# A change to a kernel

A Trainium2 kernel in raw Bass. Each change is traced through the code before it is run; then its result is given, and at the end why.

## The inputs

From the reference program:

~~~python
D_MODEL = 1024
BATCH = 1
SEQ = 256
DEPTH = 1
CHUNK = 64
CONV_A_GROUPS = 8
CONV_A_GROUP_DIM = D_MODEL // 16
CONV_A_DIM = CONV_A_GROUPS * CONV_A_GROUP_DIM
CONV_A_WIDTH = 3
DN_HEADS = 4
DN_HEAD_DIM = D_MODEL // 8
DN_DIM = DN_HEADS * DN_HEAD_DIM
DN_CONV_WIDTH = 4
MIX_DIM = CONV_A_DIM + DN_DIM
IN_PROJ_DIM = 3 * CONV_A_DIM + 4 * DN_DIM + 2 * DN_HEADS
N_GROUPS = 4
EXPERTS_PER_GROUP = 8
N_EXPERTS = N_GROUPS * EXPERTS_PER_GROUP
TOP_K = 2
EXPERT_FF = D_MODEL // 2
MOE_BLOCK = 128
EPS = 1e-6
DEPTH_2 = 2
N_EVEN = (DEPTH_2 + 1) // 2
N_ODD = DEPTH_2 // 2
RET_HEADS = 4
RET_DV = D_MODEL // 2 // RET_HEADS
RET_DK = RET_DV
ROPE_BASE = 10000.0
GLA_HEADS = 4
GLA_DV = D_MODEL // 2 // GLA_HEADS
GLA_DK = GLA_DV // 2
GLA_RANK = 16
GLA_TAU = 16.0
AB_IN = sum(AB_SIZES)
HGRN_DK = 128
HGRN_HEADS = D_MODEL // HGRN_DK
HGRN_DV = D_MODEL // HGRN_HEADS
C_IN = 4 * D_MODEL
D_FF = ((8 * D_MODEL // 3 + 255) // 256) * 256
N_EXPERTS_2 = 8
_drawn_inputs = setup_inputs
def setup_inputs(seed=0):
    out = dict(first_inputs(seed))
    for name, value in second_inputs(seed + 1).items():
        if name != "x":
            out[name + "_2"] = value
    return out
def setup_inputs(seed=0):
    import zlib
    import numpy as np
    out = dict(_drawn_inputs(seed))
    spreads = {}
    factors = {'norm_mix_g_2': 2.91,
     'norm_ffn_g_2': 9.13,
     'final_norm_g_2': 8.076,
     'gla_b_a2_2': 4.074,
     'ret_norm_g_2': 22.853,
     'gla_norm_g_2': 8.0,
     'hgrn_lb_logits_2': 8.0,
     'hgrn_norm_g_2': 30.417}
    for name, (base, spread) in spreads.items():
        noise = np.random.default_rng([zlib.crc32(name.encode()), seed]).standard_normal(out[name].shape)
        drawn = base * np.exp(spread * noise) if base else spread * noise
        out[name] = __import__('jax').numpy.asarray(drawn.astype(out[name].dtype))
    for name, factor in factors.items():
        out[name] = (out[name] * factor).astype(out[name].dtype)
    return out
~~~

## The kernel

This version passes the check below. Parts that the changes do not touch are left out, as marked.

~~~python
from contextlib import ExitStack
import concourse.bass as bass
from concourse import mybir
import numpy as np
F32 = mybir.dt.float32
F32R = mybir.dt.float32r
I32 = mybir.dt.int32
ALU = mybir.AluOpType
ACT = mybir.ActivationFunctionType
AX_X = mybir.AxisListType.X
EXP_LN = "natural_log_exp_and_others"
P = 128
T = 256
NT = T // P
D = 1024
KC = D // P
# ... lines 17 to 19 left out
HC = H4 * T
PIECE = 4096
HALF = PIECE // 2
SLOTS = 7
# ... lines 24 to 30 left out
TOKENS, HIS = 5, 6
# ... lines 32 to 39 left out
C_HALF = C_RETK + H4
C_FREQ = C_HALF + 2
# ... lines 42 to 50 left out
CONSTS = C_SMALL_END
# ... lines 52 to 74 left out
        both = p // (2 * s) == f // (2 * s)
# ... lines 76 to 95 left out
    def step(self):
        self.n += 1
        return self.sem, 1
    def name(self, what):
        assert (self.label, what) not in self.found, (self.label, what)
        self.found[self.label, what] = self.n
    def at(self, what):
        return self.sem, self.known[self.label, what] if self.known else 1
    def last(self, back=0):
        return self.sem, self.n - back
def program(nc, known, A):
    found = {}
    ctx = ExitStack()
    with ctx:
# ... lines 110 to 120 left out
        ring, ring_r = two_views("ring", [P, SLOTS, PIECE], [PIECE] * SLOTS)
        xT = sb("xT", [P, KC, T])
        hT, hT_r = two_views("hT", [P, KC, T], [KC * T])
        consts = sb("consts", [P, CONSTS])
# ... lines 125 to 132 left out
        psum = ctx.enter_context(nc.psum_tensor("psum", [P, 8, 512], F32))
# ... lines 134 to 136 left out
        before = consts[:, C_BEFORE:C_BEFORE + P]
        def level_mask(n):
            return consts[:, C_LEVEL + n * P:C_LEVEL + (n + 1) * P]
        def param(name, n=1, at=0):
            return small[:, SMALL[name] + at:SMALL[name] + at + n]
# ... lines 142 to 144 left out
        def carve_r(at, n):
            part = 0
            while at >= ARENA_CUTS[part]:
                at -= ARENA_CUTS[part]
                part += 1
            assert at + n <= ARENA_CUTS[part]
            return arena_r[part][:, at:at + n]
        def bank(b, n=1):
            return psum[:, b:b + n, :].rearrange("p b c -> p (b c)")
# ... lines 154 to 171 left out
        loaded_positions = sem("loaded_positions")
# ... lines 173 to 175 left out
        S = {s: steps(f"{s}_scalar") for s in stages}
        E = {s: steps(f"{s}_tensor") for s in stages}
        G = {s: steps(f"{s}_pool") for s in stages}
# ... lines 179 to 207 left out
        for half in range(2):
# ... lines 209 to 218 left out
        def slot_of(part, name):
            return order[part].index(name) % DENSE_SLOTS
# ... lines 221 to 247 left out
        a_pos = carve(tail_at + HC * 8, T).bitcast(I32)
# ... lines 249 to 253 left out
        def _(sp):
# ... lines 255 to 261 left out
            def send_part(part, pieces, wait_before=None, after_first=None):
                for n, (name, view) in enumerate(pieces):
                    if n == DENSE_SLOTS and after_first:
                        after_first()
                    if part == "one" and n == 1:
                        sp.dma_start(consts[:, :], A["consts"]).then_inc(loaded_consts, 16)
# ... lines 268 to 342 left out
            def positions():
                sp.wait_ge(moe_sems["moe1"]["spread_added"], trips1 * 8 + 5)
                sp.dma_start(a_pos, A["positions"]).then_inc(loaded_positions, 16)
# ... lines 346 to 360 left out
            for n, slot in enumerate(SLOT_ORDER):
                sp.wait_ge(*piece_used(last_in("two", slot) if slot < DENSE_SLOTS else "hg1"))
# ... lines 363 to 384 left out
            for half, name in enumerate(("h1", "h")):
                sp.wait_ge(*V["final"].at(name))
                ks = slice(4 * half, 4 * half + 4)
                sp.dma_start(A["out"][:, ks, :], hT[:, ks, :]).then_inc(out_written, 16)
            sp.wait_ge(out_written, 32)
        SQ = carve(0, KC * T)
        RSTD = carve(KC * T, T)
# ... lines 392 to 397 left out
        def norm_scalar(act, st, waits):
# ... lines 399 to 401 left out
            nc.scalar.activation(RSTD, bank(7)[:, 0:T], ACT.Ln, bias=eps_col, scale=1.0 / D).then_inc(*s.step())
            act.wait_ge(*s.last())
            nc.scalar.activation(RSTD, RSTD, ACT.Exp, scale=-0.5).then_inc(*s.step())
            s.name("n_rstd")
        def keep_warm(b, n):
            for _ in range(n):
                nc.tensor.matmul(bank(b)[:, 0:P], ones[:, :], ones[:, :], start=True, stop=True)
        def norm_tensor(pe, st, r, sq=SQ):
# ... lines 410 to 422 left out
        def normed(dve, st, after=lambda r: None):
            dve.wait_ge(*S[st].at("n_rstd"))
# ... lines 425 to 431 left out
        proj_count = [0]
# ... lines 433 to 438 left out
        w_hi = ring_r[HIS][:, :].rearrange("p (k n) -> p k n", n=512)
        def tokens_hi(act, st):
            for r in range(4):
                act.wait_ge(*V[st].at(f"h{r}"))
                nc.scalar.activation(quarter(tok[0], r), quarter(hT, r), ACT.Copy).then_inc(*S[st].step())
                S[st].name(f"tok_hi{r}")
# ... lines 445 to 454 left out
        TOK_NAMES, RAW_NAMES = ("tok_hi", "tok_lo"), ("raw_hi", "raw_lo")
        def raw_hi(act, st, raw, r):
            act.wait_ge(*V[st].at(f"gain{r}"))
            nc.scalar.activation(quarter(raw[0], r), quarter(hT, r), ACT.Copy).then_inc(*S[st].step())
            S[st].name(f"raw_hi{r}")
        def raw_lo(dve, st, raw, r):
            dve.wait_ge(*S[st].at(f"raw_hi{r}"))
            nc.vector.tensor_tensor(quarter(raw[1], r), quarter(hT, r), quarter(raw[0], r).bitcast(F32),
                                    ALU.subtract).then_inc(*V[st].step())
            V[st].name(f"raw_lo{r}")
        def first_product(pe, st, out, w, columns, done, tokens=tok, names=TOK_NAMES, middle=lambda: None):
            for n, c in enumerate(columns):
                for k in range(KC):
                    if n == 0 and k % 2 == 0:
                        pe.wait_ge(*S[st].at(f"{names[0]}{k // 2}"))
                    for m in range(2):
                        nc.tensor.matmul(out(n), w[m][:, k, c], tokens[0][:, k, :], start=(n == 0 and k == 0 and m == 0),
                                         stop=False, skip_group_check=True)
            middle()
            for n, c in enumerate(columns):
                for k in range(KC):
                    if n == 0 and k % 2 == 0:
                        pe.wait_ge(*V[st].at(f"{names[1]}{k // 2}"))
                    mm = nc.tensor.matmul(out(n), w[0][:, k, c], tokens[1][:, k, :], start=False, stop=(k == KC - 1),
                                          skip_group_check=True)
                done(n, mm)
        def weights_hi_of(act, st, part, name, quarters, before=None):
            _, landed_sem, value = piece(part, name)
            w = ring[:, slot_of(part, name), :].rearrange("p (k n) -> p k n", n=512)
            act.wait_ge(landed_sem, value)
            for q in quarters:
                if before is not None:
                    act.wait_ge(*E[st].at(f"{before}_q{q}"))
                c = slice(q * P, (q + 1) * P)
                nc.scalar.activation(w_hi[:, :, c], w[:, :, c], ACT.Copy).then_inc(*S[st].step())
                S[st].name(f"{name}_hi{q}")
        def weights_lo_of(eng, steps_of, st, part, name, quarters=range(4)):
            w = ring[:, slot_of(part, name), :].rearrange("p (k n) -> p k n", n=512)
            lo = ring_r[slot_of(part, name)][:, :].rearrange("p (k n) -> p k n", n=512)
            for q in quarters:
                eng.wait_ge(*S[st].at(f"{name}_hi{q}"))
                c = slice(q * P, (q + 1) * P)
# ... lines 497 to 503 stand in the diff
        def lo_ready(st, name, q):
            return (V if (name == "q" and q < 2 or st == "mix1" and (name == "z" or name == "a_b" and q >= 2)
                          or st in LO_VECTOR and name in LO_VECTOR[st]) else G)[st]\
                .at(f"{name}_lo{q}")
        def project_first(pe, st, part, name, between=lambda: None, tokens=tok, names=TOK_NAMES):
            lo = ring_r[slot_of(part, name)][:, :].rearrange("p (k n) -> p k n", n=512)
            b0 = 2 * (proj_count[0] % 2)
            proj_count[0] += 1
            for half in range(2):
                for q in (2 * half, 2 * half + 1):
                    pe.wait_ge(*lo_ready(st, name, q))
                def done(n, mm):
                    mm.then_inc(*E[st].step())
                    E[st].name(f"{name}_q{2 * half + n}")
                first_product(pe, st, lambda n: bank(b0 + half)[:, n * T:(n + 1) * T], (w_hi, lo),
                              [slice(q * P, (q + 1) * P) for q in (2 * half, 2 * half + 1)], done, tokens, names)
                E[st].name(f"{name}_{half}")
                if half == 0:
                    between()
        def project(pe, st, part, name, free, quarters=range(4), first=False):
            lo = ring_r[slot_of(part, name)][:, :].rearrange("p (k n) -> p k n", n=512)
            b0 = 2 * (proj_count[0] % 2)
            proj_count[0] += 3 in quarters
            for q in quarters:
# ... lines 528 to 544 left out
        def project_rows(pe, st, part, name, free, quarters=range(4)):
            lo = ring_r[slot_of(part, name)][:, :].rearrange("p (k n) -> p k n", n=512)
            b0 = 2 * (proj_count[0] % 2)
# ... lines 548 to 613 left out
        PROJ2 = ["bqk", "bv", "aq", "ak", "bg", "av", "ag", "out2_0", "out2_1"]
        PROJ3 = [f"h{w}{half}" for half in range(2) for w in "fqig"] + ["out3_0", "out3_1"]
        def free_by(st, names, name, marks):
            n = names.index(name)
            return (lambda half: []) if n < 2 else (lambda half: marks(names[n - 2], half))
# ... lines 619 to 644 left out
        def mixer1_tensor(pe):
# ... lines 646 to 655 left out
            tail = param("tail1", 64).rearrange("p (k n) -> p k n", n=8)
# ... lines 657 to 692 left out
            bv = ht(gcol["beta"])
# ... lines 694 to 733 left out
            for n in range(1, len(LEVELS)):
                mt = m1_mt[n % 2]
                pe.wait_ge(*G[st].at(f"MT{n}"))
# ... lines 737 to 815 left out
        def mixer1_scalar(act):
# ... lines 817 to 822 left out
            nc.scalar.activation(RSTD, bank(7)[:, 0:T], ACT.Ln, bias=eps_col, scale=1.0 / D).then_inc(*s.step())
            act.wait_ge(*s.last())
            nc.scalar.activation(RSTD, RSTD, ACT.Exp, scale=-0.5).then_inc(*s.step())
# ... lines 826 to 829 left out
            def gates():
                act.wait_ge(*v.at("logits"))
                nc.scalar.activation(gcol["t0"], gcol["beta"], ACT.Exp, scale=-1.0).then_inc(*s.step())
# ... lines 833 to 835 left out
                nc.scalar.activation(m1_g[:, 96:100], param("a_log", 4), ACT.Exp).then_inc(*s.step())
                s.name("gates")
            def keep(name, out, func=ACT.Copy, parts=range(2)):
                b0 = 2 * (PROJ1.index(name) % 2)
# ... lines 840 to 845 left out
            def two(ap, half):
# ... lines 847 to 874 left out
            for n, (w, out) in enumerate((("q", m1_AT), ("k", m1_X))):
# ... lines 876 to 878 left out
                nc.scalar.activation(out, out, ACT.Exp, scale=-0.5).then_inc(*s.step())
# ... lines 880 to 885 left out
            nc.scalar.activation(m1_ac, bank(2, 2), ACT.Ln, bias=eps_col, scale=1.0 / CH).then_inc(*s.step())
            s.name("ya_ln")
            act.wait_ge(*s.last())
            nc.scalar.activation(m1_ac, m1_ac, ACT.Exp, scale=-0.5).then_inc(*s.step())
# ... lines 890 to 892 left out
            nc.scalar.activation(m1_X, bank(4, 2), ACT.Copy).then_inc(*s.step())
# ... lines 894 to 907 left out
            nc.scalar.activation(m1_wT, bank(0, 2), ACT.Copy).then_inc(*s.step())
# ... lines 909 to 913 left out
            nc.scalar.activation(m1_X, bank(4, 2), ACT.Ln, bias=eps_col, scale=1.0 / P).then_inc(*s.step())
            act.wait_ge(*s.last())
            nc.scalar.activation(m1_X, m1_X, ACT.Exp, scale=-0.5).then_inc(*s.step())
# ... lines 917 to 935 left out
        def mixer1_vector(dve):
# ... lines 937 to 952 left out
            dve.wait_ge(*e.at("tail"))
# ... lines 954 to 963 left out
            nc.vector.tensor_scalar(gcol["t0"], gcol["t0"], 1e37, 1.0, ALU.min, ALU.add).then_inc(*v.step())
# ... lines 965 to 972 left out
            for n, w in enumerate("qkv"):
                for half in range(2):
                    dve.wait_ge(*s.at(f"{w}_{half}"))
                for tap in range(4):
                    for b in range(4):
# ... lines 978 to 983 left out
                        else:
                            dve.wait_ge(*v.last(3))
                            nc.vector.scalar_tensor_tensor(out, m1_convin[:, blk, tap:tap + T], wt, out,
                                                           ALU.mult, ALU.add).then_inc(*v.step())
# ... lines 988 to 1003 left out
            nc.vector.tensor_tensor(gcol["bg"], gcol["beta"], gcol["egc"], ALU.mult).then_inc(*v.step())
# ... lines 1005 to 1019 left out
            for tap in range(3):
                for b in range(4):
# ... lines 1022 to 1024 left out
                    else:
                        dve.wait_ge(*v.last(3))
                        nc.vector.scalar_tensor_tensor(y[:, b, :], m1_ahx[:, b, tap:tap + T], w, y[:, b, :],
                                                       ALU.mult, ALU.add).then_inc(*v.step())
# ... lines 1029 to 1176 left out
        def route_quarter(pe, m, r):
# ... lines 1178 to 1181 left out
            for k in (2 * r, 2 * r + 1):
                for t in range(NT):
                    mm = nc.tensor.matmul(bank(0)[:, t * 64:t * 64 + m.n_router], hT[:, k, t * P:(t + 1) * P],
                                          w[:, k, :], start=(k == 0 and t == 0), stop=(k == KC - 1),
                                          skip_group_check=True)
# ... lines 1187 to 1260 left out
            def do(ins):
                ins.then_inc(*v.step())
                dve.wait_ge(*v.last())
# ... lines 1264 to 1588 left out
            add_spread(n, lambda r: with_gain(dve, "mix2", n_gain, r, (sem_["spread_added"], n * 4 + r + 2)))
        MAIN, MORE = 64, 32
        TOGETHER = {0: (1, 2, 3), 3: (4, 5, 6)}
# ... lines 1592 to 1647 left out
        def moe2_tensor(pe):
# ... lines 1649 to 1671 left out
            def gather_group(i, parts):
                first = TOGETHER[i][0]
                pe.wait_ge(sem_["pick_ready"], 7 + group_of(first)[0])
                pe.wait_ge(*G[m.st].at("hrow_lo"))
                for r in parts:
                    if r == 3:
                        pe.wait_ge(sem_["gathered_kept"], gathered_at(first, 0))
# ... lines 1679 to 1686 left out
            def gate_or_up(i, what, b, ks):
                Q = BLOCKS2[b][1]
                b0 = 0 if what == "g" else 3
# ... lines 1690 to 1727 left out
            def hidden_transposed(i, b):
                Q = BLOCKS2[b][1]
                b0 = 3 if b == 0 else 0
# ... lines 1731 to 1736 left out
            def down(i, b, quarters):
# ... lines 1738 to 1740 left out
                for q in quarters:
# ... lines 1742 to 1745 left out
                    for c in range(n_c):
                        first, last = b == 0 and q == 0 and c == 0, b == 1 and q == 3 and c == n_c - 1
# ... lines 1748 to 1795 left out
            for w, first in (("shareT_done", 2), ("spread_done", 5), ("gathered", 5), ("hiddenT_done", 1)):
                pe.sem_inc(sem_[w], first)
# ... lines 1798 to 1807 left out
        def moe2_scalar(act):
# ... lines 1809 to 1819 left out
            def keep_gathered(i):
                C = slots_of(i)
                for r in range(2):
# ... lines 1823 to 1825 left out
                    nc.scalar.activation(kept, out, ACT.Copy).then_inc(sem_["gathered_kept"], 1)
# ... lines 1827 to 1831 left out
            def keep_hidden(i, b):
                Q = BLOCKS2[b][1]
                b0 = 3 if b == 0 else 0
# ... lines 1835 to 1856 left out
            for w, first in (("silu_done", 1), ("gathered_kept", 5), ("hiddenT_kept", 1)):
                act.sem_inc(sem_[w], first)
            keep_gathered(0)
            nc.scalar.activation(z_hrow[0], r_hrow, ACT.Copy).then_inc(*S[m.st].step())
            S[m.st].name("hrow_hi")
            return moe2_items(act, item)
        def moe2_pool(pool):
# ... lines 1864 to 1866 left out
            nc.gpsimd.tensor_tensor(z_hrow[1], r_hrow, z_hrow[0].bitcast(F32), ALU.subtract)\
                .then_inc(*G[m.st].step())
            G[m.st].name("hrow_lo")
        def moe2_vector(dve):
            m = M2
            sem_ = m.sem
            def pick_group(i):
                first = TOGETHER[i][0]
                if group_of(first)[0]:
                    dve.wait_ge(sem_["gathered"], gathered_at(first - 1, 3))
# ... lines 1877 to 1947 left out
            for w, first in (("share_ready", 2), ("hidden_done", 1), ("spread_added", 5), ("shareT_kept", 2)):
                dve.sem_inc(sem_[w], first)
# ... lines 1950 to 2036 left out
        def gated_scalar_rows(act, x):
            s = S[x.st]
            for b in range(x.N // 512):
                act.wait_ge(*E[x.st].at(f"{x.tag}kr{b}"))
                for half in range(2):
                    nc.scalar.activation(c_kd[half][:, b * 512:(b + 1) * 512], bank(bank_of("kr") + b), ACT.Copy,
                                         scale=consts[:, C_HALF + half:C_HALF + half + 1]).then_inc(*s.step())
# ... lines 2044 to 2102 left out
        def take_scores(dve, x, n):
            e, v = E[x.st], V[x.st]
            b0 = bank_of(f"r{n}")
            dve.wait_ge(*e.at(f"{x.tag}r{n}"))
            if n == 0:
                nc.vector.tensor_tensor(blocks(c_AT), blocks(bank(b0, 2)), spread(eye), ALU.mult).then_inc(*v.step())
# ... lines 2109 to 2116 left out
        def k_rows(pe, x, k, b0=4):
# ... lines 2118 to 2204 left out
        def attend_scalar(act, x):
            e, s, tag = E[x.st], S[x.st], x.tag
            for t in range(NT):
# ... lines 2208 to 2212 left out
                nc.scalar.activation(at, bank_heads(5 - t), ACT.Ln, bias=eps_col, scale=1.0 / P).then_inc(*s.step())
                act.wait_ge(*s.last())
                nc.scalar.activation(at, at, ACT.Exp, scale=-0.5).then_inc(*s.step())
                s.name(f"{tag}orstd{t}")
        def keep_banks(act, st, name, names, base, out, func=ACT.Copy, scale=1.0, parts=range(2)):
            e, s = E[st], S[st]
            b0 = 2 * ((base + names.index(name)) % 2)
            for half in parts:
                round_next(act, st, "two", names, name, half)
                act.wait_ge(*e.at(f"{name}_{half}"))
                nc.scalar.activation(out(half), bank(b0 + half), func, scale=scale).then_inc(*s.step())
# ... lines 2224 to 2226 left out
        B2 = len(PROJ1)
        a_q, a_k, a_v, a_gate, b_v, b_gate = (carve(tail_at + HC * n, HC) for n in range(6))
        b_q, b_k, b_g = (carve(tail_at + HC * 6 + 512 * n, 512) for n in range(3))
        a_cos, a_sin = (carve(tail_at + HC * 6 + 1536 + T * n, T) for n in range(2))
        a_ang, a_turn = (carve(tail_at + HC * 8 + T * n, T) for n in (1, 2))
# ... lines 2232 to 2240 stand in the diff
                for k in (2 * r, 2 * r + 1):
                    for t in range(NT):
                        at = k * T + t * P
                        mm = nc.tensor.matmul(bank(7)[:, 8 * t:8 * t + 8], SQ[:, at:at + P],
                                              n_weights[:, 8 * k:8 * k + 8], start=(k == 0 and t == 0),
# ... lines 2246 to 2252 stand in the diff
                    mm = nc.tensor.matmul(bank(5 - n)[:, t * P:(t + 1) * P],
                                          cols_[:, 8 * t:8 * t + 1].to_broadcast([P, P]), eye,
# ... lines 2255 to 2273 stand in the diff
                                          start=True, stop=True)
                mm.then_inc(*e.step())
                e.name(name)
            pe.wait_ge(*s.at("low"))
            for b in range(2):
                mm = nc.tensor.matmul(bank(7)[:, b * T:(b + 1) * T], param("gla_w", 256)[0:16, b * P:(b + 1) * P],
                                      b_low[0:16, :], start=True, stop=True)
            mm.then_inc(*e.step())
            e.name("z")
            proj("bv", rows_=True)
# ... lines 2284 to 2286 left out
            for name in ("aq", "ak", "bg"):
# ... lines 2288 to 2294 left out
            proj("av", (0, 1), True)
# ... lines 2296 to 2298 left out
            proj("av", (2, 3), True)
            pe.wait_ge(*v.at("k_rotated"))
            ag = ProjectionFill(proj, "ag")
            attend_tensor(pe, GLA, ag, (1, 1, 1, 0, 0))
            ag.fill(1)
# ... lines 2304 to 2306 left out
            out = OutProjection(pe, st, "two", "out2", y_cat, range(4, 8), [s.at("ag_0"), s.at("ag_1"), s.at("av_1")])
# ... lines 2308 to 2310 left out
            pe.wait_ge(*v.at("ataken"))
            attend_tensor(pe, RET, out, (1, 1, 1, 0, 1))
            out.finish(v.at("ay"), lambda r: norm_tensor(pe, "ffn", r))
        def mixer2_scalar(act, waits):
# ... lines 2315 to 2326 stand in the diff
            nc.scalar.activation(first.rearrange("p (t n) -> p t n", n=8)[:, :, 0:4], sums[:, :, 0:4], ACT.Ln,
                                 bias=eps_col, scale=1.0 / D).then_inc(*s.step())
            act.wait_ge(*s.last())
            nc.scalar.activation(second.rearrange("p (t n) -> p t n", n=8)[:, :, 0:4],
                                 first.rearrange("p (t n) -> p t n", n=8)[:, :, 0:4], ACT.Exp, scale=-1.0)\
                .then_inc(*s.step())
            s.name("n_first2")
            nc.scalar.activation(first.rearrange("p (t n) -> p t n", n=8)[:, :, 0:4],
                                 first.rearrange("p (t n) -> p t n", n=8)[:, :, 0:4], ACT.Exp, scale=-0.5)\
# ... lines 2336 to 2338 left out
            nc.scalar.activation(second.rearrange("p (t n) -> p t n", n=8)[:, :, 0:4],
                                 second.rearrange("p (t n) -> p t n", n=8)[:, :, 0:4], ACT.Ln, bias=eps_col,
                                 scale=1.0 / D).then_inc(*s.step())
            act.wait_ge(*s.last())
            nc.scalar.activation(second.rearrange("p (t n) -> p t n", n=8)[:, :, 0:4],
# ... lines 2344 to 2366 stand in the diff
            nc.scalar.activation(c_qt[:, 0:512], c_qt[:, 0:512], ACT.Ln, bias=1.0).then_inc(*s.step())
            s.name("softplus")
            keep("bv", halves(b_v))
            s.name("bv")
            n = 1
            for name, out, kw in (("aq", a_q, {}), ("ak", a_k, {"scale": float(P) ** -0.5}), ("bg", b_gate, {})):
# ... lines 2373 to 2382 left out
            keep("av", halves(a_v))
            s.name("av")
            keep("ag", halves(a_gate), parts=(0,))
            attend_scalar(act, GLA)
            keep("ag", halves(a_gate), parts=(1,))
            for b in range(2):
                act.wait_ge(*e.at(f"akr{b}"))
                for half in range(2):
                    for h in (2 * b, 2 * b + 1):
                        nc.scalar.activation(c_kd[half][:, h * T:(h + 1) * T],
                                             bank(4 + b)[:, (h % 2) * T:(h % 2 + 1) * T], ACT.Copy,
                                             scale=c_retk[:, half * 4 + h:half * 4 + h + 1]).then_inc(*s.step())
            s.name("akd")
            act.wait_ge(*s.at("ag_1"))
            nc.scalar.activation(a_gate, a_gate, ACT.Silu).then_inc(*s.step())
# ... lines 2398 to 2420 stand in the diff
                                        ALU.mult).then_inc(*v.step())
# ... lines 2422 to 2440 stand in the diff
                                               ALU.mult, ALU.mult).then_inc(*v.step())
            v.name("x")
            for half in range(2):
# ... lines 2444 to 2450 stand in the diff
                                           param("gla_b", 1, b), None, ALU.add))
            nc.vector.scalar_tensor_tensor(c_qt[:, 0:512], b_g, -1.0, b_g, ALU.mult, ALU.min).then_inc(*v.step())
            v.name("z")
            lo_on_vector(st, "bv", (2, 3))
            dve.wait_ge(*s.at("softplus"))
            do(nc.vector.scalar_tensor_tensor(b_g, b_g, 0.0, c_qt[:, 0:512], ALU.min, ALU.subtract))
# ... lines 2457 to 2463 stand in the diff
                    .then_inc(*v.step())
            v.name("bready")
            halves_lo = [(name, quarters) for name in ("aq", "ak", "bg", "av") for quarters in ((0, 1), (2, 3))]
            for n in range(NL + 1):
                gated_vector_round(dve, GLA, n, lambda: lo_on_vector(st, *halves_lo[n]))
            dve.wait_ge(*s.at("sincos"))
            turned = y_cat[:, 0:HC]
            for x, name in ((a_q, "q"), (a_k, "k")):
                dve.wait_ge(*e.at(f"rot{name}"))
                nc.vector.tensor_tensor(per_head(turned), per_head(bank(4, 2)), a_sin.unsqueeze(1).to_broadcast([P, H4, T]),
                                        ALU.mult).then_inc(*v.step())
                v.name(f"{name}_rotated")
                if name == "q":
                    lo_on_vector(st, *halves_lo[NL + 1])
                do(nc.vector.tensor_tensor(per_head(x), per_head(x), a_cos.unsqueeze(1).to_broadcast([P, H4, T]),
                                           ALU.mult))
                do(nc.vector.tensor_tensor(x, x, turned, ALU.add))
            v.name("rotated")
            ag_lo = ((0, 1), (2,), (3,))
            attend_vector(dve, GLA, lambda h, c: c_decay[:, (h // 2) * 4 + c:(h // 2) * 4 + c + 1],
                          between=lambda c: lo_on_vector(st, "ag", ag_lo[c]))
# ... lines 2485 to 2501 left out
        def cumulate(dve, x):
            v = V[x.st]
            for c in range(x.N // CH):
                g = x.g[:, c * CH:(c + 1) * CH]
                nc.vector.tensor_tensor_scan(g, ones[:, 0:CH], g, 0.0, ALU.mult, ALU.add).then_inc(*v.step())
# ... lines 2507 to 2517 left out
        def ffn_unit(n):
# ... lines 2519 to 2521 left out
            _, landed_sem, value = piece("two", name)
# ... lines 2523 to 2532 left out
        def ffn_tensor(pe):
            st = "ffn"
            e, s, v = E[st], S[st], V[st]
            def gate_first(n):
                _, lo, hi, _, name = ffn_unit(n)
# ... lines 2538 to 2544 left out
            def gate_or_up(n, a, c):
                if n == 0:
                    return gate_first(n)
                _, lo, hi, _, name = ffn_unit(n)
                tokens = tok if c else f_raw
# ... lines 2550 to 2559 left out
            def down(n, c):
                _, lo, hi, _, name = ffn_unit(n)
                pe.wait_ge(*v.at(f"hid_lo{c}"))
                if c == FFC - 1:
                    for d in range(KC):
                        x = slice(d * P, (d + 1) * P)
                        for f in range(2):
                            y = slice(f * T, (f + 1) * T)
                            mm = three(bank(4 + d // 2)[:, (d % 2) * T:(d % 2 + 1) * T], (hi[:, f, x], lo[:, f, x]),
                                       (f_hid_hi[c % 2][:, y], f_hid_lo[c % 2][:, y]), False, f == 1,
                                       skip_group_check=True)
# ... lines 2571 to 2597 left out
        def ffn_scalar(act):
            st = "ffn"
            e, s, v = E[st], S[st], V[st]
            def split(n):
# ... lines 2602 to 2605 left out
                nc.scalar.activation(hi, src, ACT.Copy).then_inc(*s.step())
                s.name(f"w_hi{n}")
            def hidden_hi(c):
# ... lines 2609 to 2611 left out
                nc.scalar.activation(f_hid_hi[c % 2], f_hid[c % 2], ACT.Copy).then_inc(*s.step())
# ... lines 2613 to 2627 left out
            act.wait_ge(*V["mix2"].at("ay"))
# ... lines 2629 to 2638 left out
            nc.scalar.activation(RSTD, bank(7)[:, 0:T], ACT.Ln, bias=eps_col, scale=1.0 / D).then_inc(*s.step())
            act.wait_ge(*s.last())
            nc.scalar.activation(RSTD, RSTD, ACT.Exp, scale=-0.5).then_inc(*s.step())
# ... lines 2642 to 2644 left out
        def ffn_weights_lo(dve, n):
            src, lo, hi, _, _ = ffn_unit(n)
            dve.wait_ge(*S["ffn"].at(f"w_hi{n}"))
            nc.vector.tensor_tensor(lo, src, hi.bitcast(F32), ALU.subtract).then_inc(*V["ffn"].step())
            V["ffn"].name(f"w_lo{n}")
        def ffn_vector(dve):
# ... lines 2651 to 2657 left out
            def scaled(out, in_):
                nc.vector.tensor_tensor(*(ap.rearrange("p (b t) -> p b t", t=T) for ap in (out, in_)),
                                        RSTD.unsqueeze(1).to_broadcast([P, 2, T]), ALU.mult).then_inc(*v.step())
# ... lines 2661 to 2699 left out
        for half in range(2):
# ... lines 2701 to 2742 left out
        def hgrn_scalar(act):
# ... lines 2744 to 2757 left out
            nc.scalar.activation(RSTD, bank(7)[:, 0:T], ACT.Ln, bias=eps_col, scale=1.0 / D).then_inc(*s.step())
            act.wait_ge(*s.last())
            nc.scalar.activation(RSTD, RSTD, ACT.Exp, scale=-0.5).then_inc(*s.step())
# ... lines 2761 to 2765 left out
            def sigmoid(half, part):
# ... lines 2767 to 2771 left out
                nc.scalar.activation(out, out, ACT.Exp, scale=-1.0).then_inc(*s.step())
                s.name(f"h{half}sig{part}")
                act.wait_ge(*s.last())
                for h in (2 * part, 2 * part + 1):
                    hs = slice(h * T, (h + 1) * T)
                    n = half * H4 + h
                    nc.scalar.activation(x.g[:, hs], x.y[:, hs], ACT.Ln, bias=c_lb[:, n:n + 1],
                                         scale=c_omlb[:, n:n + 1]).then_inc(*s.step())
                s.name(f"h{half}ln{part}")
            for part in range(2):
# ... lines 2782 to 2785 left out
                nc.scalar.activation(f, f, ACT.Exp, scale=-1.0).then_inc(*s.step())
# ... lines 2787 to 2824 left out
        def hgrn_vector(dve):
            st = "hgrn"
            e, s, v = E[st], S[st], V[st]
            def do(ins):
                ins.then_inc(*v.step())
                dve.wait_ge(*v.last())
# ... lines 2831 to 2852 left out
            def scaled(part):
                dve.wait_ge(*e.at(f"hf0_{part}"))
                nc.vector.tensor_tensor(HG[0].k[:, part * 512:(part + 1) * 512].rearrange("p (b t) -> p b t", t=T),
                                        bank(2 * (B3 % 2) + part).rearrange("p (b t) -> p b t", t=T),
                                        RSTD.unsqueeze(1).to_broadcast([P, 2, T]), ALU.mult).then_inc(*v.step())
# ... lines 2858 to 2938 left out
            route_scalar(act, M2, residual("hgrn", "out3"))
            n = moe2_scalar(act)
            final_scalar(act, [(moe_sems["moe2"]["spread_added"], n * 4 + x) for x in range(2, 6)])
# ... lines 2942 to 2948 stand in the diff
            mixer1_vector(dve)
            route_vector(dve, M1)
            moe_vector(dve, M1)
# ... lines 2952 to 2960 left out
def laid_out(inputs):
    a = {k: np.asarray(v) for k, v in inputs.items()}
# ... lines 2963 to 2967 left out
    def every(v):
        return np.broadcast_to(v.reshape(1, -1), (P, v.size))
    gla_w = np.zeros((P, 256), np.float32)
# ... lines 2971 to 2998 left out
    core = {"target_bir_lowering": False, "num_devices": 1, "dynamic_dma_scratch_size": 1024}
# ... lines 3000 to 3005 left out
~~~

## The check

Each version is built for the chip and then run in the instruction-level simulator with its race detector on. The run must end, and the outputs must be finite and agree with the reference within bounds. A version can fail by a data race, a semaphore race, a deadlock, NaN or inf, wrong values, a read of memory that it has not written, or a refusal by the build. The simulator fills memory that was never written with NaN and refuses most reads of bytes that still belong to an earlier tile.

## Change 1, to the kernel above

~~~diff
--- before.py
+++ after.py
@@ -497,7 +497,7 @@
                 eng.tensor_tensor(lo[:, :, c], w[:, :, c], w_hi[:, :, c].bitcast(F32), ALU.subtract)\
                     .then_inc(*steps_of[st].step())
                 steps_of[st].name(f"{name}_lo{q}")
-        LO_VECTOR = {"mix2": ("bv", "aq", "ak", "bg", "av", "ag"),
+        LO_VECTOR = {"mix2": ("bqk", "bv", "aq", "ak", "bg", "av", "ag"),
                      "hgrn": ("hf0", "hq0", "hi0", "hg0", "hf1", "hq1", "hi1", "hg1")}
         def lo_on_vector(st, name, quarters):
             weights_lo_of(nc.vector, V, st, "one" if st == "mix1" else "two", name, quarters)
@@ -2232,9 +2232,26 @@
         b_low = carve(tail_at + HC * 9, T)
         GLA = Gated("mix2", "b", 2, b_q, b_k, b_g, b_v, b_gate, y_cat[:, HC:2 * HC], param("gla_g"))
         RET = Gated("mix2", "a", 4, a_q, a_k, None, a_v, a_gate, y_cat[:, 0:HC], param("ret_g"))
+        m_raw = [carve_r(11424 + KC * T * n, KC * T).rearrange("p (k t) -> p k t", t=T) for n in range(2)]
         def mixer2_tensor(pe):
             st = "mix2"
             e, s, v = E[st], S[st], V[st]
+            b0 = 2 * (proj_count[0] % 2)
+            proj_count[0] += 1
+            lo = ring_r[slot_of("two", "bqk")][:, :].rearrange("p (k n) -> p k n", n=512)
+            def products(q, w, tokens, first=False, last=False):
+                for k in range(KC):
+                    mm = nc.tensor.matmul(bank(b0 + q // 2)[:, q % 2 * T:(q % 2 + 1) * T], w[:, k, q * P:(q + 1) * P],
+                                          tokens[:, k, :], start=(first and q % 2 == 0 and k == 0),
+                                          stop=(last and k == KC - 1), skip_group_check=True)
+                return mm
+            pe.wait_ge(*s.at("bqk_hi1"))
+            for r in range(4):
+                pe.wait_ge(*s.at(f"raw_hi{r}"))
+                for q in range(2):
+                    for k in (2 * r, 2 * r + 1):
+                        nc.tensor.matmul(bank(b0)[:, q * T:(q + 1) * T], w_hi[:, k, q * P:(q + 1) * P], m_raw[0][:, k, :],
+                                         start=(q == 0 and k == 0), stop=False, skip_group_check=True)
             pe.wait_ge(*v.at("n_weights"))
             for r in range(4):
                 pe.wait_ge(*s.at(f"n_sq{r}"))
@@ -2246,7 +2263,14 @@
                                               stop=(k == KC - 1), skip_group_check=True)
             mm.then_inc(*e.step())
             e.name("n_sum")
-            keep_warm(6, 7)
+            for q in range(2):
+                pe.wait_ge(*v.at(f"bqk_lo{q}"))
+                products(q, lo, m_raw[0])
+            pe.wait_ge(*v.at("raw_lo3"))
+            for q in range(2):
+                products(q, w_hi, m_raw[1], last=True).then_inc(*e.step())
+                e.name(f"bqk_q{q}")
+            e.name("bqk_0")
             for n, (steps_of, name, cols_) in enumerate(((V, "n_both", n_second), (S, "n_first", n_first))):
                 pe.wait_ge(*steps_of[st].at(name))
                 for t in range(NT):
@@ -2255,19 +2279,24 @@
                                           start=True, stop=True)
                 mm.then_inc(*e.step())
                 e.name(("n_rstd", "n_rstd_first")[n])
-            keep_warm(6, 6)
-            def low():
-                pe.wait_ge(*v.at("h"))
-                tail = param("tail2", 128).rearrange("p (k n) -> p k n", n=16)
-                for k in range(KC):
-                    mm = nc.tensor.matmul(bank(6)[0:16, 0:T], tail[:, k, :], hT[:, k, :], start=(k == 0),
-                                          stop=(k == KC - 1))
-                mm.then_inc(*e.step())
-                e.name("low")
-            project_first(pe, st, "two", "bqk", low)
+            for q in (2, 3):
+                pe.wait_ge(*v.at(f"bqk_lo{q}"))
+                products(q, w_hi, m_raw[0], first=True)
+                products(q, lo, m_raw[0])
+                products(q, w_hi, m_raw[1], last=True).then_inc(*e.step())
+                e.name(f"bqk_q{q}")
+            e.name("bqk_1")
+            pe.wait_ge(*v.at("h"))
+            tail = param("tail2", 128).rearrange("p (k n) -> p k n", n=16)
+            for k in range(KC):
+                mm = nc.tensor.matmul(bank(6)[0:16, 0:T], tail[:, k, :], hT[:, k, :], start=(k == 0),
+                                      stop=(k == KC - 1))
+            mm.then_inc(*e.step())
+            e.name("low")
             def proj(name, quarters=range(4), rows_=False):
                 (project_rows if rows_ else project)(
-                    pe, st, "two", name, free_by(st, PROJ2, name, lambda n, half: [s.at(f"{n}_{half}")]), quarters)
+                    pe, st, "two", name,
+                    free_by(st, PROJ2, name, lambda n, half: [(v if n == "bqk" else s).at(f"{n}_{half}")]), quarters)
             def rotate(x, name):
                 for half in range(2):
                     mm = nc.tensor.matmul(bank(4 + half), consts[:, C_ROT:C_ROT + P], x[:, half * 512:(half + 1) * 512],
@@ -2315,12 +2344,14 @@
             st = "mix2"
             e, s, v = E[st], S[st], V[st]
             act.preload_act_table_set(EXP_LN)
-            weights_hi_of(act, st, "two", "bqk", range(4))
+            weights_hi_of(act, st, "two", "bqk", (0, 1))
             for r in range(4):
                 act.wait_ge(*waits[r])
                 nc.scalar.activation(SQ[:, r * 512:(r + 1) * 512].rearrange("p (k t) -> p k t", t=T), quarter(xT, r),
                                      ACT.Square).then_inc(*s.step())
                 s.name(f"n_sq{r}")
+                raw_hi(act, st, m_raw, r)
+            weights_hi_of(act, st, "two", "bqk", (2, 3))
             act.wait_ge(*e.at("n_sum"))
             first, second = n_first[:, 0:16], n_second[:, 0:16]
             sums = bank(7)[:, 0:16].rearrange("p (t n) -> p t n", n=8)
@@ -2344,23 +2375,21 @@
                                  second.rearrange("p (t n) -> p t n", n=8)[:, :, 0:4], ACT.Exp, scale=-0.5)\
                 .then_inc(*s.step())
             s.name("n_second")
-            tokens_hi(act, st)
             act.wait_ge(*v.at("angles"))
             nc.scalar.activation(a_sin, a_ang, ACT.Sin).then_inc(*s.step())
             nc.scalar.activation(a_cos, a_turn, ACT.Sin).then_inc(*s.step())
             s.name("sincos")
             act.preload_act_table_set(EXP_LN)
+            tokens_hi(act, st)
+            nc.scalar.activation(RSTD, bank(5)[:, 0:T], ACT.Copy).then_inc(*s.step())
+            s.name("rstd_row")
             def keep(name, out, **kw):
                 keep_banks(act, st, name, PROJ2, B2, out, **kw)
-            for half, (name, out, scale) in enumerate((("bqk_0", b_q, 64 ** -0.5), ("bqk_1", b_k, 1.0))):
+            for half in range(2):
                 round_next(act, st, "two", PROJ2, "bqk", half)
-                act.wait_ge(*e.at(name))
-                nc.scalar.activation(out, bank(2 * (B2 % 2) + half), ACT.Copy, scale=scale).then_inc(*s.step())
-                s.name(name)
-                if half == 0:
-                    act.wait_ge(*e.at("low"))
-                    nc.scalar.activation(b_low[0:16, :], bank(6)[0:16, 0:T], ACT.Copy).then_inc(*s.step())
-                    s.name("low")
+            act.wait_ge(*e.at("low"))
+            nc.scalar.activation(b_low[0:16, :], bank(6)[0:16, 0:T], ACT.Copy).then_inc(*s.step())
+            s.name("low")
             act.wait_ge(*v.at("z"))
             nc.scalar.activation(c_qt[:, 0:512], c_qt[:, 0:512], ACT.Exp).then_inc(*s.step())
             act.wait_ge(*s.last())
@@ -2398,23 +2427,38 @@
             s.name("agate")
             act.preload_act_table_set(EXP_LN)
             attend_scalar(act, RET)
-        def mixer2_pool(pool):
-            weights_lo_of(nc.gpsimd, G, "mix2", "two", "bqk")
         def mixer2_vector(dve):
             st = "mix2"
             e, s, v = E[st], S[st], V[st]
             def do(ins):
                 ins.then_inc(*v.step())
                 dve.wait_ge(*v.last())
+            lo_on_vector(st, "bqk", (0, 1))
+            for r in range(4):
+                raw_lo(dve, st, m_raw, r)
+            lo_on_vector(st, "bqk", (2, 3))
             first, second, sums = (x[:, 0:16].rearrange("p (t n) -> p t n", n=8) for x in (n_first, n_second, bank(7)))
             dve.wait_ge(*s.at("n_first2"))
             nc.vector.tensor_tensor(second[:, :, 0:4], second[:, :, 0:4], sums[:, :, 4:8], ALU.mult)\
                 .then_inc(*v.step())
             v.name("n_second")
+            dve.wait_ge(loaded_positions, 16)
+            do(nc.vector.tensor_copy(a_ang, a_pos))
+            do(nc.vector.tensor_scalar(a_ang, a_ang, consts[:, C_FREQ:C_FREQ + 1], None, ALU.mult))
+            magic = float(3 << 22)
+            do(nc.vector.tensor_scalar(a_turn, a_ang, float(1 / (2 * np.pi)), magic, ALU.mult, ALU.add))
+            do(nc.vector.tensor_scalar(a_turn, a_turn, -magic, None, ALU.add))
             dve.wait_ge(*s.at("n_second"))
             nc.vector.tensor_tensor(second[:, :, 0:4], first[:, :, 0:4], second[:, :, 0:4], ALU.mult)\
                 .then_inc(*v.step())
             v.name("n_both")
+            for part in (6.28125, 0.0019340515136718750, 2 * np.pi - 6.28125 - 0.0019340515136718750):
+                do(nc.vector.scalar_tensor_tensor(a_ang, a_turn, -float(part), a_ang, ALU.mult, ALU.add))
+            limit = 3.1415925
+            do(nc.vector.tensor_scalar(a_ang, a_ang, limit, -limit, ALU.min, ALU.max))
+            do(nc.vector.scalar_tensor_tensor(a_turn, a_ang, -1.0, a_ang, ALU.mult, ALU.min))
+            nc.vector.tensor_scalar(a_turn, a_turn, float(np.pi / 2), None, ALU.add).then_inc(*v.step())
+            v.name("angles")
             dve.wait_ge(*e.at("n_rstd"))
             for r in range(4):
                 nc.vector.tensor_tensor(quarter(hT, r), quarter(hT, r), bank(5)[:, 0:T].unsqueeze(1).to_broadcast([P, 2, T]),
@@ -2422,19 +2466,15 @@
                 v.name(f"h{r}")
             v.name("h")
             tokens_lo(dve, st)
-            dve.wait_ge(loaded_positions, 16)
-            do(nc.vector.tensor_copy(a_ang, a_pos))
-            do(nc.vector.tensor_scalar(a_ang, a_ang, consts[:, C_FREQ:C_FREQ + 1], None, ALU.mult))
-            magic = float(3 << 22)
-            do(nc.vector.tensor_scalar(a_turn, a_ang, float(1 / (2 * np.pi)), magic, ALU.mult, ALU.add))
-            do(nc.vector.tensor_scalar(a_turn, a_turn, -magic, None, ALU.add))
-            for part in (6.28125, 0.0019340515136718750, 2 * np.pi - 6.28125 - 0.0019340515136718750):
-                do(nc.vector.scalar_tensor_tensor(a_ang, a_turn, -float(part), a_ang, ALU.mult, ALU.add))
-            limit = 3.1415925
-            do(nc.vector.tensor_scalar(a_ang, a_ang, limit, -limit, ALU.min, ALU.max))
-            do(nc.vector.scalar_tensor_tensor(a_turn, a_ang, -1.0, a_ang, ALU.mult, ALU.min))
-            nc.vector.tensor_scalar(a_turn, a_turn, float(np.pi / 2), None, ALU.add).then_inc(*v.step())
-            v.name("angles")
+            lo_on_vector(st, "bv", (0, 1))
+            for half, (out, scale) in enumerate(((b_q, 64 ** -0.5), (b_k, 1.0))):
+                dve.wait_ge(*e.at(f"bqk_{half}"))
+                dve.wait_ge(*s.at("rstd_row"))
+                nc.vector.scalar_tensor_tensor(out.rearrange("p (b t) -> p b t", t=T),
+                                               bank(2 * (B2 % 2) + half).rearrange("p (b t) -> p b t", t=T), scale,
+                                               RSTD.unsqueeze(1).to_broadcast([P, 2, T]), ALU.mult, ALU.mult)\
+                    .then_inc(*v.step())
+                v.name(f"bqk_{half}")
             dve.wait_ge(*e.at("n_rstd_first"))
             for k in range(KC):
                 nc.vector.scalar_tensor_tensor(xT[:, k, :], xT[:, k, :], param("final_g", 1, k), bank(4)[:, 0:T],
@@ -2444,7 +2484,6 @@
                 do(nc.vector.tensor_scalar(c_retk[:, half * 4:half * 4 + 4], consts[:, C_RETK:C_RETK + 4],
                                            consts[:, C_HALF + half:C_HALF + half + 1], None, ALU.mult))
             v.name("retk")
-            lo_on_vector(st, "bv", (0, 1))
             dve.wait_ge(*e.at("z"))
             for b in range(2):
                 do(nc.vector.tensor_scalar(b_g[:, b * T:(b + 1) * T], bank(7)[:, b * T:(b + 1) * T],
@@ -2457,7 +2496,7 @@
             do(nc.vector.tensor_scalar(b_g, b_g, 1.0 / 16.0, None, ALU.mult))
             cumulate(dve, GLA)
             dve.wait_ge(*v.last())
-            dve.wait_ge(*s.at("bqk_1"))
+            dve.wait_ge(*v.at("bqk_1"))
             for par in range(2):
                 nc.vector.tensor_scalar(parity(c_qt, par), b_q, consts[:, C_HALF + par:C_HALF + par + 1], None,
                                         ALU.mult)\
@@ -2942,7 +2981,6 @@
         @block.gpsimd
         def _(pool):
             mixer1_pool(pool)
-            mixer2_pool(pool)
             moe2_pool(pool)
         @block.vector
         def _(dve):
~~~

### Trace

1. The diff in order:
 - `LO_VECTOR["mix2"]` gains "bqk", so `lo_ready` points at V.
 - `m_raw` is two float32r carvings at 11424 and 13472, 2048 words each.
 - `mixer2_tensor` multiplies the bqk weights by unnormalised tokens into banks b0 and b0+1, around the norm sums (bank 7) and broadcasts (banks 5, 4). `keep_warm` goes, and `low` (bank 6) moves last.
 - `proj` takes the bqk release marks from V.
 - Scalar splits bqk in two halves, adds `raw_hi`, moves `tokens_hi` after the sines, and copies bank 5 to `RSTD`. It no longer evacuates bqk.
 - Pool's bqk remainder goes to Vector. Vector also gets `raw_lo`, earlier angles, and the evacuation with `RSTD`.
 - `c_qt` waits on V's "bqk_1". The `mixer2_pool` call goes.

2. Does `products` lose partial sums through start flags? For quarters 0 and 1, the first matmul has `start=(q == 0 and k == 0)` at r=0, k=0, q=0. It clears bank b0 and sets columns 0:256. At q=1, k=0, columns 256:512 have clear bits, so that matmul overwrites. At r=2, k=4 and 5 add, and at r=3, k=6 and 7 add. Then `products(q, lo, m_raw[0])` and `products(q, w_hi, m_raw[1], last=True)` add without start. In bank b0+1, q=2, k=0 starts; q=3 has `q % 2 == 0` false and lands on clear bits, so it overwrites first and adds afterwards. This is the first idiom in the Trainium skill's page on PSUM: one `first_mm`, disjoint columns. Each quarter gets hi·hi, lo·hi and hi·lo, 24 matmuls. The sums are complete.

3. Is the deferred scaling the same number? `h` is `hT` times `bank(5)[:, 0:T]` per token, and that factor does not depend on k. Vector computes (psum × scale) × `RSTD`, with scale 64^-0.5 for q and 1.0 for k, as before. `RSTD` is Scalar's copy of the same row. `[P, 2, T]` matches a 512-column half.

4. Can Vector overwrite `hT` before the raw copies are taken? `raw_hi` r waits on V "gain r"; `raw_lo` r waits on S "raw_hi r", and Vector passes all four before the `h{r}` multiply. Scalar's reads are therefore complete. `raw_lo` reads `hT` earlier on Vector's own queue, and PE's wait on "raw_lo3" precedes "n_rstd", which Vector waits on before writing `hT`. The order holds through a semaphore.

5. Do the engines form a cycle?
 - Scalar issues bqk_hi0,1, then sq/raw_hi for r=0..3, then bqk_hi2,3, and only then waits for "n_sum".
 - Of Scalar, PE needs bqk_hi1, raw_hi0..3 and n_sq0..3 for "n_sum": all earlier there.
 - Vector needs bqk_hi0..3 and raw_hi0..3, then "n_first2", which follows "n_sum" on Scalar.
 - PE waits for bqk_lo0,1 and raw_lo3, which Vector has issued before any wait on the norm, then for "n_both" and "n_first".
 - Vector reaches "angles" before its wait on "n_rstd"; Scalar's sines need only "angles".
 - `tokens_hi` needs `h{r}`, which needs "n_rstd"; PE supplies it before quarters 2 and 3.
 - `lo_on_vector(st, "bv", (0, 1))` waits for the bv splits in `round_next`. Their visible contract is `before` on bqk quarters, and PE finishes all four without any bv wait.
 No cycle appears.

6. The moved `dve.wait_ge(loaded_positions, 16)` now precedes "n_both". The SP DMA waits only on moe1's `trips1 * 8 + 5`, which Vector has passed by then. Its place in the SP queue is in left-out lines; `after_first` puts it after the first dense pieces, which no mix2 product has to release. Nothing printed closes a loop there.

7. Are names complete? V names `bqk_lo0..3`, `raw_lo0..3`, `bqk_0` and `bqk_1`. S names `raw_hi0..3` and "rstd_row". E names `bqk_q0..3`, `bqk_0`, `bqk_1` and "low". Each printed wait finds its name. `proj("aq")`, at index 2, asks V for bqk halves, which are there. Any wait on S "bqk_1" in left-out lines cannot be seen.

8. Is w_hi or the lo slot overwritten early? The next split waits for `bqk_q{q}`, attached to the last product that reads that quarter's w_hi and lo. PE's matmuls complete in program order by the Trainium skill's TensorE page, so that increment covers the earlier ones.

9. Is bank 5 shared badly? Vector's last read of it is `h3`; Scalar's copy follows `tokens_hi`, which waits for `h3`. Vector then reads banks b0 and b0+1 and bank 4. PE next writes bank 5 no sooner than work after `pe.wait_ge(*s.at("low"))`, and "low" is a later step of Scalar than "rstd_row". Vector's bqk reads wait for E "bqk_0" and "bqk_1". While half 0 is read, PE may write bank b0+1, a different bank. This closes.

10. `RSTD` occupies 2048..2304, after `SQ`. PE's reads of `SQ` end in "n_sum". Vector waits for "rstd_row" before reading, and its reads precede V "z", which Scalar awaits. The exact homes of `n_first` and the `c_` buffers are left out.

11. Does `m_raw` collide? It spans 11424..15520. `carve_r` asserts that each piece lies in one part, and 4096 words equal four HC, the extent of a_q, a_k, a_v and a_gate. If `tail_at` is 11424 those four are the overlaid tensors, all written after later projections that PE runs behind every `m_raw` read. `tail_at` and `ARENA_CUTS` are left out, so this fit is not proved. The float32r operands are matmul inputs written by a Scalar copy and a Vector subtract, as `tok` is.

12. Does PE's early write of bank b0 meet moe1's last spread reads? PE may begin after "raw_hi0", while Vector still adds the spread for quarters 2 and 3. The spread's banks are in left-out lines; the printed parts of moe2 do not name them. This is the remaining exposure, and nothing printed shows overlap.

13. Weighing: flags, arithmetic, names and waits close on the printed lines. The riskiest new access is the early matmul into bank b0 during moe1's tail, then the placement of `m_raw`; the first is gated by `raw_hi{r}`, itself behind `gain{r}`, and the second by the read order of step 11. If a fault shows, a race in one of these two would come first. The forecast is a pass, with reserve for the unseen banks and addresses.

Verdict before the run: it passes the check (chance of passing: 66 in 100).

### Result

The version passed the check. It also gave the right result on a Trainium2 chip.

## Why change 1 passed

A near version failed with a data race:

~~~text
PsumBankConflict: PSUM bank conflict (core 0): Activation READ(psum) and the earlier DVE READ(psum) both use PSUM bank 5, partitions 0-31, and nothing orders them: the earlier instruction is DVE instruction #465 and engine Activation is only synchronized with DVE instructions through #461.
Prior Instruction I-14788 : DVE TensorTensor out=[dt.float32@hT_set+1536:[[2048, 128], [1, 512]]] in=[dt.float32@hT_set+1536:[[2048, 128], [1, 512]], dt.float32@psum_set+2560:[[4096, 128], [0, 2], [1, 256]]] op=AluOpType.mult  update:S[mix2_vector]++1
[cut]
~~~

From that version to this one:

~~~diff
--- before.py
+++ after.py
@@ -2381,8 +2381,7 @@
             s.name("sincos")
             act.preload_act_table_set(EXP_LN)
-            act.wait_ge(*e.at("n_rstd"))
+            tokens_hi(act, st)
             nc.scalar.activation(RSTD, bank(5)[:, 0:T], ACT.Copy).then_inc(*s.step())
             s.name("rstd_row")
-            tokens_hi(act, st)
             def keep(name, out, **kw):
                 keep_banks(act, st, name, PROJ2, B2, out, **kw)
~~~

The place most easily broken is Scalar's new copy `nc.scalar.activation(RSTD, bank(5)[:, 0:T], ACT.Copy)`. Vector reads the same bank in the four multiplies that write `quarter(hT, r)`. The Trainium skill's page on PSUM says that any two of the three engines in one bank and quadrant collide, two reads included, so PE's "n_rstd" alone does not make the copy safe.

The line that keeps it right is `tokens_hi(act, st)` placed before the copy. It runs `act.wait_ge(*V[st].at(f"h{r}"))` for r = 0 to 3. The "h3" mark is the increment of the last of these four reads of bank 5, so the copy starts after that read has completed.

In the near version the copy followed `act.wait_ge(*e.at("n_rstd"))`, and `tokens_hi` came after it. Scalar and Vector were then released by the same PE mark. The message shows that pair: an Activation read of bank 5 against DVE instruction #465, a TensorTensor multiply with output at `hT_set+1536`, which is the quarter r = 3 (3 × 512). Scalar was synchronized with Vector only through #461, before the four multiplies. The passing result came from the simulator's race detector and also from a chip run.

The trace in hindsight. The forecast was right. Step 9 decided it: "Scalar's copy follows `tokens_hi`, which waits for `h3`", which is the order the near version lacked. Steps 5 to 7 and 10 to 12 rested partly on left-out lines: `round_next`, the place of the positions load in the SP queue, possible waits on S "bqk_1", the homes of `n_first` and the `c_` buffers, `tail_at`, `ARENA_CUTS`, and the banks used while the spread is added. The passing run settles for this version that none of these gave a deadlock, a missing name or a reported conflict. Step 13 ranked the early matmul into bank b0 as riskiest; the near run shows that the bank 5 copy was the place that a small reordering breaks.

To carry over. When a change adds a second engine's read of a PSUM bank, check that it is ordered against the other engine's reads of that bank and quadrant, before or after them, and not only behind the matmul that filled it.
